# A change to a kernel

A Trainium2 kernel in raw Bass. Each change is traced through the code before it is run; then its result is given, and at the end why.

## The inputs

From the reference program:

~~~python
D_MODEL = 2048
BATCH = 1
SEQ = 512
DEPTH = 1
N_MIXERS = 4
N_HEADS = 16
HEAD_DIM = D_MODEL // N_HEADS
MLA_HEADS = 16
MLA_Q_LORA = 512
MLA_KV_LORA = 512
MLA_NOPE = 128
MLA_ROPE = 64
MLA_V = 128
ROPE_THETA = 10000.0
HGRN_EXPAND = 128
HGRN_HEADS = D_MODEL // HGRN_EXPAND
HGRN_KDIM = HGRN_EXPAND
HGRN_VDIM = D_MODEL // HGRN_HEADS
HGRN_CHUNK = 64
Q_BLOCK = 128
MOBA_BLOCK = 256
MOBA_TOPK = 3
MOBA_Q_CHUNK = 16
D_FF = 4 * D_MODEL
ALPHA = float((2 * DEPTH) ** 0.25)
BETA = float((8 * DEPTH) ** -0.25)
LN_EPS = 1e-5
RMS_EPS = 1e-6
N_MLA_LAYERS = len(range(0, DEPTH, N_MIXERS))
N_HGRN_LAYERS = len(range(1, DEPTH, N_MIXERS))
N_SB_LAYERS = len(range(2, DEPTH, N_MIXERS))
N_MOBA_LAYERS = len(range(3, DEPTH, N_MIXERS))
kernel_name = "hybrid_mla_hgrn2_stickbreak_moba_deepnorm"
F32 = jnp.float32
_drawn_inputs = setup_inputs
def setup_inputs(seed: int = 0) -> dict:
    key = jax.random.key(seed)
    ks = jax.random.split(key, 20)
    def dense(k, shape, fan_in, scale=1.0):
        return jax.random.normal(k, shape, F32) * (scale * fan_in ** -0.5)
    def gain(k, shape):
        return 1.0 + 0.05 * jax.random.normal(k, shape, F32)
    D = D_MODEL
    mla_in_w = MLA_Q_LORA + MLA_KV_LORA + MLA_ROPE
    return {
        "x": jax.random.normal(ks[0], (BATCH, SEQ, D), F32),
        "mla_w_in": dense(ks[1], (N_MLA_LAYERS, D, mla_in_w), D),
        "mla_q_norm": gain(ks[2], (N_MLA_LAYERS, MLA_Q_LORA)),
        "mla_kv_norm": gain(ks[3], (N_MLA_LAYERS, MLA_KV_LORA)),
        "mla_w_uq": dense(ks[4], (N_MLA_LAYERS, MLA_Q_LORA, MLA_HEADS * (MLA_NOPE + MLA_ROPE)), MLA_Q_LORA),
        "mla_w_ukv": dense(ks[5], (N_MLA_LAYERS, MLA_KV_LORA, MLA_HEADS * (MLA_NOPE + MLA_V)), MLA_KV_LORA),
        "mla_w_o": dense(ks[6], (N_MLA_LAYERS, MLA_HEADS * MLA_V, D), MLA_HEADS * MLA_V, BETA),
        "hgrn_w_in": dense(ks[7], (N_HGRN_LAYERS, D, 4 * D), D),
        "hgrn_lb_logits": 0.1 * jax.random.normal(ks[8], (DEPTH, D), F32),
        "hgrn_o_norm": gain(ks[9], (N_HGRN_LAYERS, D)),
        "hgrn_w_o": dense(ks[10], (N_HGRN_LAYERS, D, D), D, BETA),
        "sb_w_in": dense(ks[11], (N_SB_LAYERS, D, 3 * D), D),
        "sb_w_o": dense(ks[12], (N_SB_LAYERS, D, D), D, BETA),
        "moba_w_in": dense(ks[13], (N_MOBA_LAYERS, D, 3 * D), D),
        "moba_w_o": dense(ks[14], (N_MOBA_LAYERS, D, D), D, BETA),
        "ln_g": gain(ks[15], (DEPTH, 2, D)),
        "ln_b": 0.02 * jax.random.normal(ks[16], (DEPTH, 2, D), F32),
        "mlp_w1": dense(ks[17], (DEPTH, D, D_FF), D),
        "mlp_w2": dense(ks[18], (DEPTH, D_FF, D), D_FF, BETA),
    }
def setup_inputs(seed=0):
    import zlib
    import numpy as np
    out = dict(_drawn_inputs(seed))
    spreads = {}
    factors = {'mla_q_norm': 8.0, 'mla_kv_norm': 8.0}
    for name, (base, spread) in spreads.items():
        noise = np.random.default_rng([zlib.crc32(name.encode()), seed]).standard_normal(out[name].shape)
        drawn = base * np.exp(spread * noise) if base else spread * noise
        out[name] = __import__('jax').numpy.asarray(drawn.astype(out[name].dtype))
    for name, factor in factors.items():
        out[name] = (out[name] * factor).astype(out[name].dtype)
    return out
~~~

## The kernel

This version passes the check below. Parts that the changes do not touch are left out, as marked.

~~~python
import concourse.bass as bass
from concourse import mybir
from contextlib import ExitStack
P = 128
D = 2048
S = 512
KD = D // P
TT = S // P
LORA = 512
KL = LORA // P
HEADS = 16
PAIRS = HEADS // 2
NOPE, ROPE, VDIM = 128, 64, 128
# ... lines 14 to 19 left out
HB = 1024
IN_TILES = 2 * KL + 1
IN_HB = 2 * IN_TILES
QKV_HB = 4
HB_QKV = IN_HB
HB_O = HB_QKV + QKV_HB * PAIRS
O_HB = CG * KD // 2
# ... lines 27 to 32 stand in the diff
SCORE_COLS = 1280
A22, A11, A12, S1, S2, S3, S4 = range(7)
STEP_OF = (A11, A12, S2, S1, S3, S4, A22)
STEPS = 7
# ... lines 37 to 39 left out
HK = KD // 2
# ... lines 41 to 52 left out
LAST_UP_OF_SLOT = tuple(max(u for u in range(STEPS) if UP_SLOT[u] == s) for s in range(SLOTS))
RESIDUAL_FROM = 3
LAST_ORDER = (0, 1, 2, 3, 5, 4, 6)
PIECE = 512
KB = 1024
PLAIN = 2
# ... lines 59 to 71 left out
def mla_mlp_program(nc, xT, x, w, w_up, w_down, const, gain, ln, out):
    f32, f32r = mybir.dt.float32, mybir.dt.float32r
    ALU, ACT, AX = mybir.AluOpType, mybir.ActivationFunctionType, mybir.AxisListType
    with ExitStack() as ctx:
        arena = ctx.enter_context(nc.sbuf_tensor("arena", [P, 53200], f32))
        base = nc.sbuf_base - 53200 * 4
        place = [base]
        def sb(name, shape, dt=f32, at=None):
            size = 4
            for n in shape[1:]:
                size *= n
            if at is None:
                at = place[0]
                place[0] += size
            assert at + size <= base + 53200 * 4, name
            return nc.alloc_sbuf_tensor_at(name, shape, dt, offset=at)
        def sem(name):
            return ctx.enter_context(nc.semaphore(name))
        act_hi, act_lo = sb("act_hi", [P, KD, S], f32r), sb("act_lo", [P, KD, S], f32r)
        mid_hi, mid_lo = sb("mid_hi", [P, 8, S], f32r), sb("mid_lo", [P, 8, S], f32r)
        overlay = place[0]
        assert overlay == base + 96 * KB
        probs = sb("probs", [P, 2, SCORE_COLS])
        pt_hi = sb("pt_hi", [P, 2, SCORE_COLS], f32r)
        pt_lo = sb("pt_lo", [P, 2, SCORE_COLS], f32r)
        load_area = place[0]
        k_hi, k_lo = sb("k_hi", [P, 2, S], f32r), sb("k_lo", [P, 2, S], f32r)
        qr = sb("qr", [P, 2, S], f32r)
        halves = (slice(0, 64), slice(64, 128))
        kr_hi, kr_lo = sb("kr_hi", [P, S], f32r), sb("kr_lo", [P, 2, S], f32r)
        place[0] += 2 * KB
        v_hi, v_lo = sb("v_hi", [P, TT, 2 * VDIM], f32r), sb("v_lo", [P, TT, 2 * VDIM], f32r)
        rot, swap = sb("rot", [P, S]), sb("swap", [P, S])
        rope_table = sb("rope_table", [P, 2 * S])
        rope_cos, rope_sin = rope_table[:, 0:S], rope_table[:, S:2 * S]
        assert place[0] <= base + 164 * KB
        q_hi, q_lo = act_hi[:, HEADS - 2:HEADS, :], act_lo[:, HEADS - 2:HEADS, :]
        x_raw = sb("x_raw", [P, KD, S], at=load_area)
# ... lines 110 to 115 stand in the diff
        table = sb("table", [P, 2 * P])
        ident = table[:, 0:P]
        mask = table[:, P:2 * P]
        ident_r, mask_r = sb("ident_r", [P, P], f32r), sb("mask_r", [P, P], f32r)
        ones = sb("ones", [P, P])
        gains = sb("gains", [P, 8 + 2 * KD])
        small = sb("small", [P, 160])
# ... lines 123 to 131 left out
        rows = sb("rows", [P, TT, D], at=base + 80 * KB)
        up_act = [None] * STEPS
        for step, left in enumerate(STEP_OF):
            up_act[left] = tuple(sb(f"up_{part}{left}", [P, HK, HT], f32r, at=base + (UP_ACT_AT[step] + 8 * i) * KB)
                                 for i, part in enumerate(("hi", "lo")))
        a21 = up_act[S3]
        norm_t = sb("norm_t", [P, KD, 2, HT], at=base + 112 * KB)
        sum_1 = sb("sum_1", [P, HK, HT], at=base + 80 * KB)
        sum_2 = sb("sum_2", [P, HK, HT], at=base + 88 * KB)
        b12, t3, b22_0, b11_0, b21_0, b22_1 = (sb(f"up_{name}", [P, HB], at=base + (148 + 4 * i) * KB)
                                               for i, name in enumerate(("b12", "t3", "b22_0", "b11_0", "b21_0", "b22_1")))
        b11_1, b21_1 = (sb(f"up_{name}_1", [P, HB], at=base + (134 + 4 * i) * KB) for i, name in enumerate(("b11", "b21")))
        b11, b21, b22 = (b11_0, b11_1), (b21_0, b21_1), (b22_0, b22_1)
        hidden = sb("hidden", [P, 8, HT], at=base + 112 * KB)
        h_hi, h_lo = (sb(f"h_{part}", [P, STEPS, HT], f32r, at=base + (120 + 7 * i) * KB)
                      for i, part in enumerate(("hi", "lo")))
        kept = sb("kept", [P, 3, HT], at=base + 144 * KB)
        acc = sb("acc", [P, TT, D], at=base + 80 * KB)
        down_act = [sb(f"down_act{s}", [P, 2, CK, HT], f32r, at=base + DOWN_ACT_AT[s] * KB) for s in range(STEPS)]
        residual = sb("residual", [P, 2, D // 2], at=base + 112 * KB)
        ln_rows = [sb(f"ln_rows{i}", [P, D], at=base + (8, 120)[i] * KB) for i in range(2)]
        d_b12, d_b11, d_b22_0 = (sb(f"d_{name}", [P, 2, HB], at=base + (148 + 8 * i) * KB)
                                 for i, name in enumerate(("b12", "b11", "b22_0")))
        d_b21 = sb("d_b21", [P, 2, HB], at=base + 134 * KB)
        d_t3, d_b22_1 = sb("d_t3", [P, 2, HB], at=base + 56 * KB), sb("d_b22_1", [P, 2, HB], at=base)
        d_b22 = (d_b22_0, d_b22_1)
        rows_kept = nc.dram_tensor("rows_kept", (TT, P, D), f32).ap()
        acts_kept = nc.dram_tensor("acts_kept", (DOWN_CHUNKS, STEPS, P, 2, CK, HT), f32).ap()
# ... lines 160 to 173 stand in the diff
        latent_scaled, latent_hi, latent_split = sem("latent_scaled"), sem("latent_hi"), sem("latent_split")
        rope_done, rope_swapped, rope_cosined = sem("rope_done"), sem("rope_swapped"), sem("rope_cosined")
        rope_sined, rope_rotated, rope_hi, rope_split = sem("rope_sined"), sem("rope_rotated"), sem("rope_hi"), sem("rope_split")
        zeroed = sem("zeroed")
# ... lines 178 to 193 left out
        b11_loaded, b21_loaded, b22_loaded = ([sem(f"{name}_loaded{i}") for i in range(2)] for name in ("b11", "b21", "b22"))
# ... lines 195 to 205 left out
        residual_gained, residual_biased, residual_added = sem("residual_gained"), sem("residual_biased"), sem("residual_added")
        first_gains_loaded, last_gains_loaded = sem("first_gains_loaded"), sem("last_gains_loaded")
        block = ctx.enter_context(nc.Block())
        @block.sync
# ... lines 210 to 222 stand in the diff
                      .then_inc(raw_loaded[s], 16)
            def load_up(buffer, i, role, loaded):
                sp.dma_start(buffer[:, :], w_up[4 * i + role]).then_inc(loaded, 16)
# ... lines 226 to 242 left out
            sp.wait_ge(w_split, N_HB)
# ... lines 244 to 351 left out
            def store_piece(t, i):
                cols = slice(PIECE * i, PIECE * i + PIECE)
                sp.dma_start(out[t][:, cols], acc[:, t, cols]).then_inc(stored[t], 16)
# ... lines 355 to 362 left out
                sp.wait_ge(stored[t], 16 * CG)
        @block.gpsimd
        def _(pool):
            def rest(turn, s):
# ... lines 367 to 373 stand in the diff
                rest(N_HB // SLOTS, s)
            for g in range(2):
                part = slice(4 * g, 4 * g + 4)
                pool.wait_ge(up_act_hi, 3 + g)
                pool.tensor_tensor(up_act[A12][1][:, part, :], norm_t[:, HK + 4 * g:HK + 4 * g + 4, 0, :],
                                   up_act[A12][0][:, part, :].bitcast(f32), ALU.subtract).then_inc(up_act_lo_pool, 1)
            def residual_part(r, h):
                first = D // 2 * (r % 2) + PIECE * h
                return residual[:, r % 2, PIECE * h:PIECE * h + PIECE], slice(first, first + PIECE)
            def beside_evictions(q, i):
                if i == 0:
                    pool.wait_ge(down_lo_b, STEPS * q + 3)
                elif i == 1:
                    pool.wait_ge(down_t_made, 8 * q + 8)
                elif i == 2:
# ... lines 389 to 391 left out
            def gain_residual(q, r, h):
                part, cols = residual_part(r, h)
# ... lines 394 to 397 left out
                pool.tensor_tensor(part, part, ln_rows[0][:, cols], ALU.mult).then_inc(residual_gained, 1)
            def bias_residual(q, r, h):
                part, cols = residual_part(r, h)
                pool.wait_ge(residual_gained, 2 * r + h + 1)
                beside_evictions(q, 2 * h + 1)
                pool.tensor_tensor(part, part, ln_rows[1][:, cols], ALU.add).then_inc(residual_biased, 1)
# ... lines 404 to 410 left out
            for t in range(TT):
                for i in range(CG if t < TT - 1 else 2):
                    part = slice(PIECE * i, PIECE * i + PIECE)
                    pool.wait_ge(gained, CG * t + i + 1)
                    pool.tensor_tensor(acc[:, t, part], acc[:, t, part], ln_rows[1][:, part], ALU.add).then_inc(out_made[t], 1)
        @block.scalar
# ... lines 417 to 439 stand in the diff
                if j == KL:
                    act.wait_ge(ssq_done, 1)
                act.activation(latent[:, j, :], bank[:, j % 2, :], ACT.Copy)
                act.activation(square[:, j % KL, :], bank[:, j % 2, :], ACT.Square).then_inc(latent_kept, 1)
                weights(2 * j + SLOTS + 1)
            def root_of(n, cols=slice(0, TT)):
                act.wait_ge(var_made, n + 1)
                act.activation(root[:, cols], ssq[:, cols], ACT.Sqrt).then_inc(root_made, 1)
            def latent_his(g):
                for j in range(KL * g, KL * g + KL):
                    act.wait_ge(latent_scaled, j + 1)
                    act.activation(mid_hi[:, j, :], latent[:, j, :], ACT.Copy).then_inc(latent_hi, 1)
            def rope_swap(r):
# ... lines 453 to 455 left out
                for q in range(4):
                    last = act.activation(swap[32 * q:32 * q + 32, :],
                                          bank[32 * (q ^ 1):32 * (q ^ 1) + 32, 0 if r is KEY else 6, :], ACT.Copy)
# ... lines 459 to 469 left out
            weights(HB_QKV + 2)
            latent_his(1)
            rope_swap(KEY)
            weights(HB_QKV + 3)
            def key_rope_hi():
                act.wait_ge(rope_rotated, 1)
                act.activation(kr_hi[:, :], rot[:, :], ACT.Copy).then_inc(rope_hi, 1)
            def proj_copy(pair, m, dst, b):
                act.wait_ge(proj_done, 6 * pair + m + 1)
                act.activation(dst, bank[:, b, :], ACT.Copy).then_inc(proj_hi, 1)
            def query(pair, h):
                proj_copy(pair, h, q_hi[:, h, :], 6 + h)
            def rope_query(pair):
                weights(HB_QKV + QKV_HB, pair)
                rope_swap(pair + 1)
            def rope_query_hi(pair):
                act.wait_ge(rope_rotated, pair + 2)
                for half, h in zip(halves, range(2)):
                    last = act.activation(qr[half, h, :], rot[half, :], ACT.Copy)
                last.then_inc(rope_hi, 1)
            def key(pair, h):
                if h:
                    weights(HB_QKV + QKV_HB + 1, pair)
                proj_copy(pair, 2 + h, k_hi[:, h, :], 7 - h)
                if h:
                    weights(HB_QKV + QKV_HB + 2, pair)
            def values(pair):
                for i in range(2):
                    proj_copy(pair, 4 + i, v_hi[:, 2 * i:2 * i + 2, :], 7 - i)
                weights(HB_QKV + QKV_HB + 3, pair)
# ... lines 500 to 506 left out
            def prob_t_his(pair, h):
                act.wait_ge(transposed, 2 * pair + h + 1)
                for a, b in ((0, 512), (512, SCORE_COLS)):
                    act.activation(pt_hi[:, h, a:b], score_bank(h)[:, a:b], ACT.Copy).then_inc(pt_hi_made, 1)
            def head_out_hi(pair, h):
                act.wait_ge(pv_done, 2 * pair + h + 1)
                act.activation(act_hi[:, bass.ds(2 * pair + h, 1), :].rearrange("p o s -> p (o s)"), bank[:, 3 * h, :],
                               ACT.Copy).then_inc(o_hi_made, 1)
# ... lines 515 to 541 left out
            with act.Fori(0, PAIRS - 1) as pair:
# ... lines 543 to 547 left out
            with act.Fori(0, O_HB // SLOTS - 1) as turn:
                for s in range(SLOTS):
                    weights(HB_O + SLOTS + s, turn)
            def affine(n):
                a, g = n // HK, n % HK
                act.wait_ge(t_done, n + 1)
                for k in (2 * g, 2 * g + 1):
                    last = act.activation(norm_t[:, k, a, :], bank[:, 4 + n % 4, HT * (k % 2):HT * (k % 2) + HT], ACT.Identity,
                                          scale=gains[:, 8 + k:9 + k], bias=gains[:, 8 + KD + k:9 + KD + k])
                last.then_inc(t_act, 1)
            def act_his(left, source, first, g):
                part = slice(4 * g, 4 * g + 4)
                act.activation(up_act[left][0][:, part, :], source[:, first + 4 * g:first + 4 * g + 4, :], ACT.Copy)\
                    .then_inc(up_act_hi, 1)
            def plain_weights(i, n):
                loaded = (b11_loaded[0], b12_loaded, b21_loaded[0], b22_loaded[i])[n]
                act.wait_ge(loaded, 16 * (i + 1) if n != B22 else 16)
                if i == 0:
                    act.wait_ge(w_used, N_HB - 3 + n)
# ... lines 567 to 569 left out
                act.activation(w_hi[:, PLAIN_SLOT[n], :], source[:, :], ACT.Copy).then_inc(up_hi, 1)
            def up_weights(i, u, source):
# ... lines 572 to 575 left out
                act.activation(w_hi[:, UP_SLOT[u], :], source[:, :], ACT.Copy).then_inc(up_hi, 1)
# ... lines 577 to 589 left out
            def keep_product(i, n, of, after):
                act.wait_ge(up_unit, up_steps(i, after - 1))
                act.activation(kept[:, n, :], of[:, 0:HT], ACT.Copy).then_inc(p_kept, 1)
# ... lines 593 to 602 left out
            def hidden_hi(i):
# ... lines 604 to 606 left out
                act.activation(h_hi[:, :, :], hidden[:, 1:8, :], ACT.Copy).then_inc(h_hi_made, 1)
# ... lines 608 to 640 left out
            def split_sums(left, source, first, made):
                for g in range(2):
                    act.wait_ge(sum_made, made + g + 1)
                    act_his(left, source, first, g)
# ... lines 645 to 693 left out
            for t in range(2):
                root_of(2 + t, slice(t, t + 1))
# ... lines 696 to 700 left out
            root_of(4, slice(2, 3))
# ... lines 702 to 704 left out
            act.wait_ge(w_used, N_HB - SLOTS)
            for g in range(2):
                act_his(A12, norm_t[:, :, 0, :], HK, g)
            root_of(5, slice(3, 4))
# ... lines 709 to 713 left out
            for g in range(2):
                act.wait_ge(t_act, HK // 2 + g + 1)
                act.wait_ge(t_dve, HK // 2 + g + 1)
                act.activation(a21[0][:, 4 * g:4 * g + 4, :], norm_t[:, 4 * g:4 * g + 4, 1, :], ACT.Copy).then_inc(up_act_hi, 1)
# ... lines 718 to 723 left out
            def spread_ln(row, part, b):
                act.activation(bank[:, b, :], ln_rows[row][:, PIECE * part:PIECE * part + PIECE], ACT.Copy)\
                    .then_inc(ln_spread, 1)
            def down_weights(q, n):
# ... lines 728 to 742 left out
                act.activation(w_hi[:, DOWN_SLOT[n], :], source[:, ab, :], ACT.Copy).then_inc(down_hi, 1)
# ... lines 744 to 771 left out
            root_of(6, slice(0, 2))
# ... lines 773 to 778 left out
            for t in range(2, TT):
                root_of(5 + t, slice(t, t + 1))
# ... lines 781 to 783 left out
        def _(dve):
# ... lines 785 to 789 left out
            def inv_root(n, src, scale, eps, cols=slice(0, TT)):
                ssq, root, inv, tmp, rstd = (v[:, cols] for v in all_roots)
# ... lines 792 to 798 left out
            def inv_root_of_row(n, t):
                ssq, root, inv, tmp, rstd = (v[:, t:t + 1] for v in all_roots)
                dve.tensor_scalar(ssq, moments[:, t, 1:2], 1.0, LN_EPS, ALU.mult, ALU.add).then_inc(var_made, 1)
                dve.wait_ge(root_made, n + 1)
                link(dve.reciprocal(inv, root))
                link(dve.tensor_scalar(tmp, inv, inv, ssq, ALU.mult, ALU.mult))
# ... lines 805 to 812 stand in the diff
            dve.wait_ge(x_split, KD)
            for h in range(2):
                last = dve.memset(kr_lo[64 - 64 * h:128 - 64 * h, h, :].bitcast(f32), 0.0)
            last.then_inc(zeroed, 1)
# ... lines 817 to 828 left out
            def latent_los(g):
                for j in range(KL * g, KL * g + KL):
                    dve.wait_ge(latent_hi, j + 1)
                    dve.tensor_tensor(mid_lo[:, j, :], latent[:, j, :], mid_hi[:, j, :].bitcast(f32), ALU.subtract)\
# ... lines 833 to 849 left out
            def key_rope_lo():
                dve.wait_ge(rope_hi, 1)
                dve.wait_ge(zeroed, 1)
                for half, h in zip(halves, range(2)):
                    last = dve.tensor_tensor(kr_lo[half, h, :], rot[half, :], kr_hi[half, :].bitcast(f32), ALU.subtract)
                last.then_inc(rope_split, 1)
            def proj_rest(pair, m, lo, hi, b):
                dve.wait_ge(proj_hi, 6 * pair + m + 1)
                dve.tensor_tensor(lo, bank[:, b, :], hi.bitcast(f32), ALU.subtract).then_inc(proj_split, 1)
# ... lines 859 to 862 left out
            def rope_query_lo(pair):
                dve.wait_ge(rope_hi, pair + 2)
                for half, other, h in zip(halves, halves[::-1], range(2)):
                    last = dve.tensor_tensor(qr[other, h, :], rot[half, :], qr[half, h, :].bitcast(f32), ALU.subtract)
# ... lines 867 to 869 left out
            def values(pair):
                for i in range(2):
                    part = slice(2 * i, 2 * i + 2)
# ... lines 873 to 891 left out
            def prob_t_los(pair, h):
                for i, (a, b) in enumerate(((0, 512), (512, SCORE_COLS))):
                    dve.wait_ge(pt_hi_made, 4 * pair + 2 * h + i + 1)
                    dve.tensor_tensor(pt_lo[:, h, a:b], score_bank(h)[:, a:b], pt_hi[:, h, a:b].bitcast(f32),
                                      ALU.subtract).then_inc(pt_split, 1)
            def head_out_lo(pair, h):
                dve.wait_ge(o_hi_made, 2 * pair + h + 1)
                head = bass.ds(2 * pair + h, 1)
                dve.tensor_tensor(act_lo[:, head, :].rearrange("p o s -> p (o s)"), bank[:, 3 * h, :],
                                  act_hi[:, head, :].rearrange("p o s -> p (o s)").bitcast(f32), ALU.subtract)\
# ... lines 902 to 932 left out
            with dve.Fori(0, PAIRS - 1) as pair:
# ... lines 934 to 957 left out
            def affine(n):
                a, g = n // HK, n % HK
                dve.wait_ge(t_done, n + 1)
                for k in (2 * g, 2 * g + 1):
                    last = dve.tensor_scalar(norm_t[:, k, a, :], bank[:, 4 + n % 4, HT * (k % 2):HT * (k % 2) + HT],
                                             gains[:, 8 + k:9 + k], gains[:, 8 + KD + k:9 + KD + k], ALU.mult, ALU.add)
                last.then_inc(t_dve, 1)
            def left_lo(parts, source, first, count):
                for g in range(2):
                    part = slice(4 * g, 4 * g + 4)
                    dve.wait_ge(up_act_hi, count + g + 1)
                    dve.tensor_tensor(parts[1][:, part, :], source[:, first + 4 * g:first + 4 * g + 4, :],
                                      parts[0][:, part, :].bitcast(f32), ALU.subtract).then_inc(up_act_lo, 1)
            def up_rest(i, u):
# ... lines 972 to 974 left out
                dve.tensor_tensor(w_lo[:, s, :], source[:, :], w_hi[:, s, :].bitcast(f32), ALU.subtract).then_inc(up_lo, 1)
            def plain_rest(i, n):
                s, source = PLAIN_SLOT[n], (b11[0], b12, b21[0], b22[i])[n]
                dve.wait_ge(up_hi, 4 * i + n + 1)
                dve.tensor_tensor(w_lo[:, s, :], source[:, :], w_hi[:, s, :].bitcast(f32), ALU.subtract).then_inc(up_lo, 1)
            def b11_ready(i):
                dve.wait_ge(b11_loaded[i % 2], 16 * (i // 2 + (2 if i % 2 == 0 else 0)))
            def up_t3(i):
# ... lines 983 to 986 left out
                dve.tensor_tensor(t3[:, :], b22[i % 2][:, :], b12[:, :], ALU.subtract).then_inc(up_t_made, 1)
            def up_t1(i):
                b11_ready(i)
                dve.wait_ge(up_t_made, 4 * (i - PLAIN) + 1)
                dve.tensor_tensor(b12[:, :], b12[:, :], b11[i % 2][:, :], ALU.subtract).then_inc(up_t_made, 1)
# ... lines 992 to 995 left out
            def up_t4(i):
                dve.wait_ge(up_lo, up_parts(i, 1))
                dve.wait_ge(up_t_made, 4 * (i - PLAIN) + 3)
                dve.tensor_tensor(b21[i % 2][:, :], b21[i % 2][:, :], b11[i % 2][:, :], ALU.subtract).then_inc(up_t_made, 1)
# ... lines 1000 to 1004 left out
            def hidden_sums(i):
                dve.wait_ge(h_made, i + 1)
                dve.tensor_tensor(hidden[:, 4, :], hidden[:, 0, :], hidden[:, 1, :], ALU.add).then_inc(h_sums, 1)
                dve.tensor_tensor(hidden[:, 6, :], hidden[:, 2, :], hidden[:, 0, :], ALU.subtract).then_inc(h_sums, 1)
                dve.wait_ge(h_sums, 4 * i + 1)
                dve.tensor_tensor(hidden[:, 5, :], hidden[:, 4, :], hidden[:, 2, :], ALU.subtract).then_inc(h_sums, 1)
                dve.wait_ge(h_sums, 4 * i + 3)
                dve.tensor_tensor(hidden[:, 7, :], hidden[:, 3, :], hidden[:, 5, :], ALU.subtract).then_inc(h_sums, 1)
# ... lines 1013 to 1069 left out
            def down_rest(q, pos):
                s = step_at(q, pos)
                source = (d_b11, d_b21, d_b11, d_b12, d_t3, d_b22[q % 2], d_b21)[s]
                for ab, made in enumerate((down_lo, down_lo_b)):
                    n = 2 * pos + ab
                    dve.wait_ge(down_hi, UNITS * q + n + 1)
                    dve.tensor_tensor(w_lo[:, DOWN_SLOT[n], :], source[:, ab, :], w_hi[:, DOWN_SLOT[n], :].bitcast(f32),
                                      ALU.subtract).then_inc(made, 1)
# ... lines 1078 to 1134 left out
            def measure_rows(first, col):
                for t in range(2):
                    measure(first + t, col)
# ... lines 1138 to 1195 left out
            def lo_last(ab):
                n, made = 12 + ab, (down_lo, down_lo_b)[ab]
                dve.wait_ge(down_hi, UNITS * (PERIODS - 1) + n + 1)
                dve.tensor_tensor(w_lo[:, DOWN_SLOT[n], :], d_b21[:, ab, :], w_hi[:, DOWN_SLOT[n], :].bitcast(f32),
                                  ALU.subtract).then_inc(made, 1)
            def first_rows():
                two = slice(0, 2)
# ... lines 1203 to 1301 left out
        def _(pe):
            read_out = [0]
            def weights_read():
                read_out[0] += 1
            def product(out_, a_hi, a_lo, b_hi, b_lo, start, stop, more=False):
                first_pass = pe.matmul(out_, a_hi, b_hi, start=start, stop=False, skip_group_check=more)
                if read_out[0]:
                    first_pass.then_inc(w_used, read_out[0])
                    read_out[0] = 0
                pe.matmul(out_, a_hi, b_lo, start=False, stop=False, skip_group_check=more)
                return pe.matmul(out_, a_lo, b_hi, start=False, stop=stop, skip_group_check=more)
            def stream_tile(n, slot, dst, ready=None):
                for half in range(2):
                    s = (slot + half) % SLOTS
                    pe.wait_ge(w_split, n + half + 1)
                    for kk in range(KD // 2):
                        k = half * KD // 2 + kk
                        if ready:
                            ready(k)
                        cols = slice(P * kk, P * kk + P)
                        last = product(dst, w_hi[:, s, cols], w_lo[:, s, cols], act_hi[:, k, :], act_lo[:, k, :],
                                       k == 0, k == KD - 1)
                    weights_read()
                return last
            def in_tile(j, b, ready=None):
                if j >= 2:
                    pe.wait_ge(latent_kept, j - 1)
                return stream_tile(2 * j, 2 * b, bank[:, b, :], ready)
            def sum_squares(g):
                pe.wait_ge(latent_kept, KL * g + KL)
                for t in range(TT):
                    for j in range(KL):
                        last = pe.matmul(bank[:, 2, TT * g + t:TT * g + t + 1], square[:, j, P * t:P * t + P], ones[:, 0:1],
                                         start=j == 0, stop=j == KL - 1)
                last.then_inc(ssq_done, 1)
            def spread_inverse(g):
                pe.wait_ge(diag_made, g + 1)
                if g:
                    pe.wait_ge(latent_scaled, KL)
# ... lines 1341 to 1355 stand in the diff
            in_tile(5, 1, first_squares_midway).then_inc(in_done, 1)
            in_tile(6, 0).then_inc(in_done, 1)
            spread_inverse(0)
            in_tile(7, 1).then_inc(in_done, 1)
# ... lines 1360 to 1365 left out
            stream_tile(16, 0, bank[:, 0, :], squares_midway).then_inc(rope_done, 1)
            def head_tile(pair, hb, at, lat, dst, width=P):
                s = (HB_QKV + hb) % SLOTS
                pe.wait_ge(w_split, HB_QKV + QKV_HB * pair + hb + 1)
                for k in range(KL):
                    cols = slice(at + width * k, at + width * k + P)
                    last = product(dst, w_hi[:, s, cols], w_lo[:, s, cols], mid_hi[:, lat + k, :], mid_lo[:, lat + k, :],
                                   k == 0, k == KL - 1)
                return last
            def first(pair):
                return isinstance(pair, int) and pair == 0
            def query(pair, h):
                if first(pair):
# ... lines 1379 to 1383 left out
                if h:
                    weights_read()
            def rope_query(pair):
                pe.wait_ge(proj_split, 6 * pair + 1)
                head_tile(pair, 1, 0, 0, bank[:, 6, :]).then_inc(rope_done, 1)
                weights_read()
            def key(pair, h):
                if h == 0:
                    if first(pair):
# ... lines 1393 to 1397 left out
                if h:
                    weights_read()
            def value(pair, i):
                s = (HB_QKV + 3) % SLOTS
                pe.wait_ge(w_split, HB_QKV + QKV_HB * pair + 4)
                pe.wait_ge(proj_split, 6 * pair + 3 + i)
                for half in range(2):
                    tok = slice(P * (2 * i + half), P * (2 * i + half) + P)
                    for k in range(KL):
                        cols = slice(2 * VDIM * k, 2 * VDIM * k + 2 * VDIM)
                        last = product(bank[:, 7 - i, 256 * half:256 * half + 256], mid_hi[:, KL + k, tok],
                                       mid_lo[:, KL + k, tok], w_hi[:, s, cols], w_lo[:, s, cols], k == 0, k == KL - 1)
                last.then_inc(proj_done, 1)
                if i:
                    weights_read()
            def scores(pair, h):
# ... lines 1414 to 1416 left out
                if not first(pair):
                    pe.wait_ge(o_split, 2 * pair + h - 1)
                for t in range(TT):
                    q, keys = slice(P * t, P * t + P), slice(0, P * (t + 1))
                    dst = score_bank(h)[:, SCORE_AT[t]:SCORE_AT[t] + P * (t + 1)]
                    product(dst, q_hi[:, h, q], q_lo[:, h, q], k_hi[:, h, keys], k_lo[:, h, keys], True, False)
# ... lines 1423 to 1434 left out
            def weigh_values(pair, h):
# ... lines 1436 to 1438 left out
                for k in range(TT):
                    at, n = PROB_T_AT[k], S - P * k
                    v = slice(VDIM * h, VDIM * h + VDIM)
                    last = product(bank[:, 3 * h, P * k:S], v_hi[:, k, v], v_lo[:, k, v], pt_hi[:, h, at:at + n],
                                   pt_lo[:, h, at:at + n], k == 0, k == TT - 1)
                last.then_inc(pv_done, 1)
            def row_part(cg, parity, m, t):
                s = (HB_O + m) % SLOTS
# ... lines 1447 to 1449 left out
                for kk in range(2):
                    k = 2 * m + kk
                    tok = slice(P * t, P * t + P)
                    cols = slice(512 * kk, 512 * kk + 512)
                    last = product(dst, act_hi[:, k, tok], act_lo[:, k, tok], w_hi[:, s, cols], w_lo[:, s, cols],
                                   k == 0, k == KD - 1)
                if m == KD // 2 - 1:
                    last.then_inc(block_done, 1)
            def first_row_parts():
                pe.wait_ge(proj_split, 6 * PAIRS)
                for m in range(EARLY):
                    pe.wait_ge(w_split, HB_O + m + 1)
# ... lines 1462 to 1491 left out
            with pe.Fori(1, PAIRS - 1) as pair:
                attention(pair, True)
            attention(PAIRS - 1, False)
            def row_block(cg, m, n):
                pe.wait_ge(w_split, n + 1)
                for t in range(2 if cg == 0 and m < EARLY else TT):
                    row_part(cg, cg % 2, m, t)
                weights_read()
            def transpose_rows(n, tiles=range(2), ends=True):
# ... lines 1501 to 1506 left out
                elif a and g == 0:
# ... lines 1508 to 1510 left out
                for kk in range(2):
                    k = 2 * g + kk
                    for t in tiles:
                        last = pe.transpose(bank[:, 4 + n % 4, HT * kk + P * t:HT * kk + P * t + P],
# ... lines 1515 to 1517 left out
            for cg in range(CG):
                for m in range(KD // 2 - (SLOTS if cg == CG - 1 else 0)):
                    if cg == 0 and m == KD // 2 - 1:
                        pe.wait_ge(o_split, HEADS)
                    row_block(cg, m, HB_O + KD // 2 * cg + m)
            for t in range(TT):
# ... lines 1524 to 1526 left out
                for i in range(SLOTS):
                    if t == 0:
                        pe.wait_ge(w_split, N_HB - SLOTS + i + 1)
                    row_part(CG - 1, 1, KD // 2 - SLOTS + i, t)
                    if t == TT - 1:
                        weights_read()
            def up_products(u, parity, ready=None):
# ... lines 1534 to 1536 left out
                for k in range(HK):
                    if ready and k % 4 == 0:
                        pe.wait_ge(ready[0], ready[1] + k // 4 + 1)
                    cols = slice(P * k, P * k + P)
                    last = product(dst, w_hi[:, s, cols], w_lo[:, s, cols], a_hi[:, k, :], a_lo[:, k, :],
                                   u in (0, 1, 3) and k == 0, k == HK - 1, u in (2, 4, 5, 6))
                last.then_inc(up_unit, 1)
            def plain_step(i, u, ready=None):
# ... lines 1545 to 1547 left out
                for k in range(HK):
                    if ready and k % 4 == 0:
                        pe.wait_ge(ready[0], ready[1] + k // 4 + 1)
                    cols = slice(P * k, P * k + P)
                    last = product(bank[:, b, 0:HT], w_hi[:, s, cols], w_lo[:, s, cols], a_hi[:, k, :], a_lo[:, k, :],
# ... lines 1553 to 1584 left out
            def up_pair(i, parity):
                first = isinstance(i, int) and i == PLAIN
                second = isinstance(i, int) and i == PLAIN + 1
# ... lines 1588 to 1625 left out
            def down_part_products(s, n, parity, t):
# ... lines 1627 to 1629 left out
                for kk in range(2):
                    k, tok, cols = 2 * ab + kk, slice(P * t, P * t + P), slice(512 * kk, 512 * kk + 512)
# ... lines 1632 to 1634 left out
            def down_period(q, parity, c, end=False):
                first = isinstance(q, int) and q == 0
                second = isinstance(q, int) and q == 1
# ... lines 1638 to 1737 left out
~~~

## The check

Each version is built for the chip and then run in the instruction-level simulator with its race detector on. The run must end, and the outputs must be finite and agree with the reference within bounds. A version can fail by a data race, a semaphore race, a deadlock, NaN or inf, wrong values, a read of memory that it has not written, or a refusal by the build. The simulator fills memory that was never written with NaN and refuses most reads of bytes that still belong to an earlier tile.

## Change 1, to the kernel above

~~~diff
--- before.py
+++ after.py
@@ -27,6 +27,9 @@
 N_HB = HB_O + O_HB
 SLOTS = 4
 RAWS = 2
+FIRST_COLS = 2 * P
+FIRST_X = 4
+WARM = 10
 EARLY = 2
 SCORE_AT = {0: 0, 2: 128, 3: 512, 1: 1024}
 PROB_T_AT = {0: 0, 1: 512, 3: 896, 2: 1024}
@@ -110,6 +113,7 @@
         latent = sb("latent", [P, 2 * KL, S], at=overlay)
         square = sb("square", [P, KL, S], at=overlay + 4 * 2 * KL * S)
         diag = sb("diag", [P, TT, P], at=overlay + 4 * 3 * KL * S)
+        first_raw = sb("first_raw", [P, SLOTS, HB], at=base + 64 * KB)
         raw = sb("raw", [P, RAWS, HB], at=base + 164 * KB)
         place[0] = base + 172 * KB
         w_hi, w_lo = sb("w_hi", [P, SLOTS, HB], f32r), sb("w_lo", [P, SLOTS, HB], f32r)
@@ -160,14 +164,17 @@
         bank = ctx.enter_context(nc.psum_tensor("bank", [P, 8, 512], f32))
         def score_bank(h):
             return bank[:, 3 * h:3 * h + 3, :].rearrange("p b n -> p (b n)")
+        x_tile_loaded = [sem(f"x_tile_loaded{k}") for k in range(FIRST_X)]
         x_loaded = [sem(f"x_loaded{i}") for i in range(KD // 2)]
+        first_loaded, second_loaded = ([sem(f"{name}_loaded{j}") for j in range(n)] for name, n in (("first", 2), ("second", SLOTS)))
+        first_hi, first_lo = sem("first_hi"), sem("first_lo")
         table_loaded, gains_loaded = sem("table_loaded"), sem("gains_loaded")
         rows_loaded = [sem(f"rows_loaded{t}") for t in range(TT)]
         stored = [sem(f"stored{t}") for t in range(TT)]
         raw_loaded = [sem(f"raw_loaded{i}") for i in range(RAWS)]
         w_hi_made, w_split, w_used = sem("w_hi_made"), sem("w_split"), sem("w_used")
         x_hi_made, x_split = sem("x_hi_made"), sem("x_split")
-        consts_made = sem("consts_made")
+        consts_made, ones_made = sem("consts_made"), sem("ones_made")
         in_done, latent_kept, squared = sem("in_done"), sem("latent_kept"), sem("squared")
         ssq_done, var_made, root_made, dve_chain = sem("ssq_done"), sem("var_made"), sem("root_made"), sem("dve_chain")
         diag_made, inv_spread = sem("diag_made"), sem("inv_spread")
@@ -210,13 +217,32 @@
         def _(sp):
             def load_x(i):
                 sp.dma_start(x_raw[:, 2 * i:2 * i + 2, :], xT[:, 2 * i:2 * i + 2, :]).then_inc(x_loaded[i], 16)
-            sp.dma_start(raw[:, 0, :], w[0]).then_inc(raw_loaded[0], 16)
-            load_x(0)
-            load_x(1)
-            sp.dma_start(raw[:, 1, :], w[1]).then_inc(raw_loaded[1], 16)
-            for i in range(2, KD // 2):
+            def load_x_tile(k):
+                sp.dma_start(x_raw[:, k, :], xT[:, k, :]).then_inc(x_tile_loaded[k], 16)
+            def load_first(j):
+                sp.dma_start(first_raw[:, j, 0:FIRST_COLS], w[2 * j, :, 0:FIRST_COLS]).then_inc(first_loaded[j], 16)
+            def load_rest(j):
+                sp.dma_start(first_raw[:, j, FIRST_COLS:HB], w[2 * j, :, FIRST_COLS:HB]).then_inc(second_loaded[j], 16)
+            def load_second(j):
+                sp.dma_start(first_raw[:, 2 + j, :], w[2 * j + 1]).then_inc(second_loaded[2 + j], 16)
+            load_first(0)
+            load_x_tile(0)
+            load_first(1)
+            load_x_tile(1)
+            load_rest(0)
+            load_x_tile(2)
+            load_rest(1)
+            load_x_tile(3)
+            load_x(2)
+            load_x(3)
+            load_second(0)
+            load_x(4)
+            load_second(1)
+            for i in range(5, KD // 2):
                 load_x(i)
-            with sp.Fori(1, N_HB // RAWS) as i:
+            for s in range(RAWS):
+                sp.dma_start(raw[:, s, :], w[SLOTS + s]).then_inc(raw_loaded[s], 16)
+            with sp.Fori(SLOTS // RAWS + 1, N_HB // RAWS) as i:
                 for s in range(RAWS):
                     sp.wait_ge(w_split, RAWS * i + s - RAWS + 1)
                     sp.dma_start(raw[:, s, :], w[bass.ds(RAWS * i + s, 1)].rearrange("o p n -> (o p) n"))\
@@ -367,7 +393,8 @@
                 pool.wait_ge(w_hi_made, SLOTS * turn + s + 1)
                 pool.tensor_tensor(w_lo[:, s, :], raw[:, s % RAWS, :], w_hi[:, s, :].bitcast(f32), ALU.subtract)\
                     .then_inc(w_split, 1)
-            with pool.Fori(0, N_HB // SLOTS) as turn:
+            pool.wait_ge(w_split, SLOTS)
+            with pool.Fori(1, N_HB // SLOTS) as turn:
                 for s in range(SLOTS):
                     rest(turn, s)
             for s in range(N_HB % SLOTS):
@@ -417,23 +444,29 @@
         def _(act):
             def weights(n, turns=0):
                 s = n % SLOTS
-                act.wait_ge(raw_loaded[s % RAWS], 16 * (SLOTS // RAWS * turns + n // RAWS + 1))
-                if n >= SLOTS:
-                    act.wait_ge(w_used, SLOTS * turns + n - SLOTS + 1)
+                act.wait_ge(raw_loaded[s % RAWS], 16 * (SLOTS // RAWS * turns + n // RAWS - SLOTS // RAWS + 1))
+                act.wait_ge(w_used, SLOTS * turns + n - SLOTS + 1)
                 act.activation(w_hi[:, s, :], raw[:, s % RAWS, :], ACT.Copy).then_inc(w_hi_made, 1)
+            def first_weights(j):
+                act.wait_ge(first_loaded[j], 16)
+                act.activation(w_hi[:, j, 0:FIRST_COLS], first_raw[:, j, 0:FIRST_COLS], ACT.Copy).then_inc(first_hi, 1)
+            def second_weights(s):
+                act.wait_ge(second_loaded[s], 16)
+                cols = slice(FIRST_COLS if s < 2 else 0, HB)
+                act.activation(w_hi[:, s, cols], first_raw[:, s, cols], ACT.Copy).then_inc(w_hi_made, 1)
             for k in range(KD):
-                if k in (0, 3):
-                    weights(k // 3)
-                act.wait_ge(x_loaded[k // 2], 16)
+                if k < 2:
+                    first_weights(k)
+                if k in (2, 3, 8, 10):
+                    second_weights((2, 3, 8, 10).index(k))
+                act.wait_ge(x_tile_loaded[k] if k < FIRST_X else x_loaded[k // 2], 16)
                 act.activation(act_hi[:, k, :], x_raw[:, k, :], ACT.Copy).then_inc(x_hi_made, 1)
-            weights(2)
             act.dma_start(table[:, :], const[:, 0:2 * P]).then_inc(table_loaded, 16)
             act.dma_start(rope_table[:, :], const[:, 2 * P:2 * P + 2 * S]).then_inc(table_loaded, 16)
             act.dma_start(gains[:, :], gain).then_inc(gains_loaded, 16)
             act.wait_ge(table_loaded, 32)
             act.activation(ident_r[:, :], ident, ACT.Copy)
             act.activation(mask_r[:, :], mask, ACT.Copy).then_inc(consts_made, 1)
-            weights(3)
             def keep_latent(j):
                 weights(2 * j + SLOTS)
                 act.wait_ge(in_done, j + 1)
@@ -805,8 +838,21 @@
                 link(dve.tensor_scalar(tmp, tmp, -0.5, 1.5, ALU.mult, ALU.add))
                 link(dve.tensor_scalar(rstd, inv, tmp, None, ALU.mult))
                 dve.tensor_scalar(nmr[:, t:t + 1], moments[:, t, 0:1], rstd, -1.0, ALU.mult, ALU.mult).then_inc(row_scaled, 1)
-            dve.memset(ones[:, :], 1.0).then_inc(consts_made, 1)
+            dve.memset(ones[:, :], 1.0).then_inc(ones_made, 1)
+            def first_weights(j):
+                dve.wait_ge(first_hi, j + 1)
+                dve.tensor_tensor(w_lo[:, j, 0:FIRST_COLS], first_raw[:, j, 0:FIRST_COLS], w_hi[:, j, 0:FIRST_COLS].bitcast(f32),
+                                  ALU.subtract).then_inc(first_lo, 1)
+            def second_weights(s):
+                dve.wait_ge(w_hi_made, s + 1)
+                cols = slice(FIRST_COLS if s < 2 else 0, HB)
+                dve.tensor_tensor(w_lo[:, s, cols], first_raw[:, s, cols], w_hi[:, s, cols].bitcast(f32), ALU.subtract)\
+                   .then_inc(w_split, 1)
             for k in range(KD):
+                if k < 2:
+                    first_weights(k)
+                if k in (2, 3, 8, 10):
+                    second_weights((2, 3, 8, 10).index(k))
                 dve.wait_ge(x_hi_made, k + 1)
                 dve.tensor_tensor(act_lo[:, k, :], x_raw[:, k, :], act_hi[:, k, :].bitcast(f32), ALU.subtract)\
                    .then_inc(x_split, 1)
@@ -1341,15 +1387,37 @@
                 for t in range(TT):
                     last = pe.matmul(bank[:, 3, P * t:P * t + P], ones[:, :], diag[:, t, :], start=True, stop=True)
                 last.then_inc(inv_spread, 1)
+            def first_product(j, k):
+                if k < 2:
+                    pe.wait_ge(first_lo, j + 1)
+                elif k == 2 or k == KD // 2:
+                    pe.wait_ge(w_split, j + (1 if k == 2 else 3))
+                pe.wait_ge(x_split, k + 1)
+                s, kk = j + 2 * (k // (KD // 2)), k % (KD // 2)
+                cols = slice(P * kk, P * kk + P)
+                return product(bank[:, j, :], w_hi[:, s, cols], w_lo[:, s, cols], act_hi[:, k, :], act_lo[:, k, :],
+                               k == 0, k == KD - 1)
+            pe.wait_ge(ones_made, 1)
+            for i in range(WARM):
+                pe.matmul(bank[:, 7, 0:P], ones[:, :], ones[:, :], start=True, stop=True)
+            for g in range(KD // 4):
+                for j in range(2):
+                    for k in range(2 * g, 2 * g + 2):
+                        last = first_product(j, k)
+                    if g == KD // 4 - 1:
+                        weights_read()
+            for g in range(KD // 4, KD // 2 - 2):
+                for j in range(2):
+                    for k in range(2 * g, 2 * g + 2):
+                        last = first_product(j, k)
             for j in range(2):
-                def x_ready(k, j=j):
-                    if j == 0:
-                        pe.wait_ge(x_split, k + 1)
-                last = stream_tile(2 * j, 2 * j, bank[:, j, :], x_ready)
+                for k in range(KD - 4, KD):
+                    last = first_product(j, k)
                 last.then_inc(in_done, 1)
+                weights_read()
             for j in range(2, 5):
                 in_tile(j, j % 2).then_inc(in_done, 1)
-            pe.wait_ge(consts_made, 2)
+            pe.wait_ge(consts_made, 1)
             def first_squares_midway(k):
                 if k == 5:
                     sum_squares(0)
~~~

### Trace

1. Hunks in order.
 - Constants `FIRST_COLS`=256, `FIRST_X`=4, `WARM`=10.
 - `first_raw` [P,4,1024] at base+64 KB.
 - New semaphores: four `x_tile_loaded`, two `first_loaded`, four `second_loaded`, `first_hi`, `first_lo`, `ones_made`.
 - SP: the opening loads are split. w[0..3] goes to `first_raw`, and `raw` starts with w[4], w[5]. The Fori starts at 3.
 - Pool: waits for `w_split` 4; its turn loop starts at 1.
 - ACT: `weights` has shifted counts; the first four half blocks come through `first_weights` and `second_weights`.
 - DVE: `ones_made` replaces its increment of `consts_made`; it splits the first four blocks.
 - PE: warm-up in bank 7, interleaved tiles 0 and 1 in banks 0 and 1, and `consts_made` waited at 1.

2. Addresses. `act_hi` takes 0–32 KB, `act_lo` 32–64, `mid_hi` 64–80, `mid_lo` 80–96. `first_raw` is 4×4 KB, so 64–80, exactly over `mid_hi`. `overlay` is 96. The three score buffers take 30 KB, so `x_raw` is at 126–158. `latent`, `square` and `diag` end at 122. Summing from 126 KB puts `rope_table` at 158–162, and `raw` is at 164–172. The one new overlap is `mid_hi`. Its first printed writer is `latent_his`, on ACT, after `act.wait_ge(latent_scaled, j + 1)`. The readers of `first_raw` are ACT itself and DVE. DVE's reads end in `w_split` 4, which PE awaits before tile 1's k=8, so before `in_done` 2, `latent_kept`, the sums of squares and `inv_spread`. The scaling follows that chain, so the overwrite is ordered.

3. Are all bytes of `first_raw` loaded before they are read? `load_first(j)` gives slot j columns 0:256 from w[2j], counted by `first_loaded[j]`. `load_rest(j)` gives 256:1024, counted by `second_loaded[j]`. `load_second(j)` gives slot 2+j from w[2j+1], counted by `second_loaded[2+j]`. ACT `first_weights(j)` waits for `first_loaded[j]`; `second_weights(s)` waits for `second_loaded[s]` and takes `FIRST_COLS` onward for s<2, otherwise the whole row. Each semaphore has one DMA and a full wait of 16, as the Trainium skill's DMA page requires for landed data. Covered.

4. x loads. k=0..3 use `x_tile_loaded[k]`, loaded singly. k=4..15 use `x_loaded[2..7]`, and SP issues `load_x` for 2, 3, 4 and then 5..7. `x_loaded[0]` and `[1]` are no longer incremented, and no printed line waits for them.

5. Splitting. ACT adds to `first_hi` at k=0,1 and to `w_hi_made` at k=2,3,8,10, for s=0,1,2,3. DVE waits for `first_hi` j+1 and `w_hi_made` s+1 at the same trips. ACT and DVE use the same trip order, and ACT never waits for DVE in that loop, so no cycle arises. The DVE values of `w_split` are 1..4 for slots 0..3.

6. PE operands. Tile j uses `s = j + 2 * (k // 8)`: tile 0 reads slots 0 (w[0]) and 2 (w[1]); tile 1 reads slots 1 (w[2]) and 3 (w[3]). Those are half blocks 2j and 2j+1, as `stream_tile(2*j, ...)` read before. For k=0,1 the columns are 0:256, and the wait is `first_lo` j+1. At k=2 it is `w_split` j+1; at k=8, `w_split` j+3, which is 3 for slot 2 and 4 for slot 3. The waits at k=2 and k=8 cover the later k on the same queue. The three loop groups give k 0..7, 8..11 and 12..15: all sixteen, each once per tile, with start at 0 and stop at 15. The two groups are open together, but in banks 0 and 1; by the Trainium skill's PSUM page a `first_mm` clears only its own bank, so neither loses its sum.

7. `w_used`. After k=7 of tile 0 `weights_read` makes one pending, and tile 1's k=6 matmul posts value 1; slot 0 is read by then, since matmuls complete in program order by the Trainium skill's TensorE page. Tile 0's k=8 posts 2 (slot 1). Tile 1's k=12 posts 3 (slot 2). Tile 2's first product posts 4 (slot 3). ACT `weights(4)` overwrites slot 0 at `w_used` 1, `weights(5)` slot 1 at 2, `weights(6)` slot 2 at 3, `weights(7)` slot 3 at 4. The order of freeing is exactly 0,1,2,3. The total after two tiles is still 4, so later constants such as `N_HB - SLOTS` hold.

8. Could ACT and PE block each other there? `keep_latent(0)` runs `weights(4)` (needs 1), then waits for `in_done` 1, keeps the latent, and runs `weights(5)` (needs 2). PE reaches value 3 and `in_done` 2 from the first four slots alone. Tile 2 needs `latent_kept` 1 and `w_split` 5, given by `weights(4)` and Pool; its first product posts 4, which `weights(7)` at the end of `keep_latent(1)` needs. Its second half needs `w_split` 6, made from `weights(5)`. No cycle.

9. `raw` counts. For n=4 the wait is 16*(2−2+1)=16, matching the first load of w[4] into slot 0. n=6 needs 32; SP at i=3, s=0 waits for `w_split` 5, the split of block 4, and loads w[6]. A middle trip, pair 3 with n=22: 16*(6+11−2+1)=256, the sixteenth load of slot 0; block 4*3+22=34 is load (34−4)/2+1=16. The last index of slot 0 obeys the same formula. Pool turn 1 waits for `w_hi_made` 5, which is block 4. All agree.

10. Does `w_split` with two producers make an ambiguous wait? Pool's `wait_ge(w_split, SLOTS)` precedes its first increment, so 1..4 are always DVE's and 5 onward Pool's. PE's waits of 1 to 4 cannot be met by Pool. Closed.

11. Warm-up. `ones` is written by DVE's memset, and PE waits for `ones_made`. Bank 7 receives start/stop fp32 matmuls with `ones` as both operands; nothing is read there until later projections, which PE also writes, after these in program order. `sum_squares` and `spread_inverse` use `ones` after the same wait.

12. `consts_made` can now reach 1 only; the printed PE wait is changed to 1. Any other wait for it lies in lines left out and cannot be decided here. Thirteen semaphores are added; the total cannot be formed from the printed lines.

13. Forecast: the riskiest access is `first_raw` over `mid_hi`, closed by `act.wait_ge(latent_scaled, j + 1)` behind the chain from `w_split` 4. The slot remapping, counts and deferred releases all agree, and no fault follows from the steps. A pass is expected.

Verdict before the run: it passes the check (chance of passing: 88 in 100).

### Result

The version passed the check.

## Why change 1 passed

A near version failed with a semaphore race:

~~~text
SemaphoreRace: Activation (I-1014) increments semaphore 137:consts_made from 1 to 2 and is not ordered after PE (I-6903)'s wait for it >= 1, which can be met by DVE (I-3405) (incremented it to 1) and also by this update: on hardware the wait may pass after either.
~~~

From that version to this one:

~~~diff
--- before.py
+++ after.py
@@ -175,5 +175,5 @@
         w_hi_made, w_split, w_used = sem("w_hi_made"), sem("w_split"), sem("w_used")
         x_hi_made, x_split = sem("x_hi_made"), sem("x_split")
-        consts_made = sem("consts_made")
+        consts_made, ones_made = sem("consts_made"), sem("ones_made")
         in_done, latent_kept, squared = sem("in_done"), sem("latent_kept"), sem("squared")
         ssq_done, var_made, root_made, dve_chain = sem("ssq_done"), sem("var_made"), sem("root_made"), sem("dve_chain")
@@ -839,5 +839,5 @@
                 link(dve.tensor_scalar(rstd, inv, tmp, None, ALU.mult))
                 dve.tensor_scalar(nmr[:, t:t + 1], moments[:, t, 0:1], rstd, -1.0, ALU.mult, ALU.mult).then_inc(row_scaled, 1)
-            dve.memset(ones[:, :], 1.0).then_inc(consts_made, 1)
+            dve.memset(ones[:, :], 1.0).then_inc(ones_made, 1)
             def first_weights(j):
                 dve.wait_ge(first_hi, j + 1)
@@ -1398,5 +1398,5 @@
                 return product(bank[:, j, :], w_hi[:, s, cols], w_lo[:, s, cols], act_hi[:, k, :], act_lo[:, k, :],
                                k == 0, k == KD - 1)
-            pe.wait_ge(consts_made, 1)
+            pe.wait_ge(ones_made, 1)
             for i in range(WARM):
                 pe.matmul(bank[:, 7, 0:P], ones[:, :], ones[:, :], start=True, stop=True)
@@ -1418,5 +1418,5 @@
             for j in range(2, 5):
                 in_tile(j, j % 2).then_inc(in_done, 1)
-            pe.wait_ge(consts_made, 2)
+            pe.wait_ge(consts_made, 1)
             def first_squares_midway(k):
                 if k == 5:
~~~

The change makes PE use `ones` before anything else, for the `WARM` matmuls, while ACT's constants are needed only later, after tile 4. In the near version both facts shared one counter: DVE's memset and ACT's copy of `mask_r` each did `.then_inc(consts_made, 1)`, and PE waited first for 1, then for 2.

The early wait for 1 meant "the memset is done", but ACT's increment could meet it as well. The message says so: the wait `>= 1` "can be met by DVE (I-3405)" and also by Activation I-1014, which nothing orders after PE's wait. Had ACT come first, PE could have read `ones` before the memset.

The passing version gives the memset its own semaphore: `dve.memset(ones[:, :], 1.0).then_inc(ones_made, 1)` with `pe.wait_ge(ones_made, 1)`. `consts_made` then has ACT as its only printed producer, and `pe.wait_ge(consts_made, 1)` is unambiguous. The rule is that a wait must not be open to an increment that is ordered neither after the wait nor after the increments that the wait counted.

The unchanged kernel's DVE and ACT also shared the counter; there PE waited only for 2, the full sum, which needs both.

Another shared counter, `w_split`, is kept in order by `pool.wait_ge(w_split, SLOTS)`: DVE alone gives 1 to 4.

On a chip. No chip run of this version is shown, and a pass in the simulator leaves that open.

The trace in hindsight. The forecast was right. Steps 11 and 12 met the deciding place: PE waits for `ones_made`, and `consts_made` "can now reach 1 only". Step 10 closed the like risk on `w_split`.

Step 4 holds at "`x_loaded[0]` and `[1]` are no longer incremented": ACT's printed wait skips them for k below 4.

Step 13 names `first_raw` over `mid_hi` as the riskiest access; the near run shows the `consts_made` split was the tighter place, which step 12 treated only as a count.

Recounted: slot frees 0, 1, 2, 3 at `w_used` 1 to 4; block 34 is load 16 of slot 0, wait 256. Step 2 says too much at "The one new overlap is `mid_hi`": `up_act` and `down_act` take their offsets from `UP_ACT_AT` and `DOWN_ACT_AT`, whose values are in lines left out, so the printed code does not show whether they also lie over 64–80 KB.

Step 12 left other `consts_made` waits and the semaphore total to unprinted lines; the pass settles both for the build and the simulator.

To carry over. When a change adds an earlier wait on a semaphore that two engines increment, check whether the lower value can be met by either increment; a partial count that either can meet names no producer unless the increments are ordered or the other increment is ordered after the wait.
